# Relocating the router's per-token rank columns and reworking the overflow-block path of the expert stage on the Pool, PE and Vector engines

A Trainium2 kernel in raw Bass, reviewed for correctness before it was run.

## The reference

~~~python
import math
import jax, jax.numpy as jnp
from jax import lax
import numpy as np
D_MODEL = 1024
BATCH = 1
SEQ = 128
DEPTH = 1
DEC_BATCH = 1
DEC_SEQ = 512
PAST_LEN = 128
GRID_W = 64
CONV_W = 512
CONV_K = 3
RET_HEADS = 4
RET_DK = 128
RET_DV = 128
RET_W = RET_HEADS * RET_DV
MIX_W = CONV_W + RET_W
IN_COLS = 3 * CONV_W + 2 * RET_HEADS * RET_DK + 2 * RET_W
CHUNK = 128
N_GROUPS = 4
EXPERTS_PER_GROUP = 8
N_EXPERTS = N_GROUPS * EXPERTS_PER_GROUP
TOP_K_INNER = 2
D_EXPERT = 256
ROPE_BASE = 10000.0
EPS = 1e-6
kernel_name = "hybrid_conv_retention_hmoe_diffusion_step"
def rmsnorm(x, g):
    xf = x.astype(jnp.float32)
    r = xf * lax.rsqrt(jnp.mean(xf * xf, axis=-1, keepdims=True) + EPS)
    return (r * g.astype(jnp.float32)).astype(x.dtype)
def modulation(cvec, w, b, dtype):
    h = jax.nn.silu(cvec.astype(jnp.float32)) @ w.astype(jnp.float32) + b.astype(jnp.float32)
    h = h.reshape(cvec.shape[0], 1, 6 * D_MODEL).astype(dtype)
    return jnp.split(h, 6, axis=-1)
def conv3(u, w):
    pad = [(0, 0)] * (u.ndim - 2) + [(1, 1), (0, 0)]
    up = jnp.pad(u, pad)
    return w[0] * up[..., :-2, :] + w[1] * up[..., 1:-1, :] + w[2] * up[..., 2:, :]
def grid_rope(L):
    pos = jnp.arange(L)
    row = (pos // GRID_W).astype(jnp.float32)
    col = (pos % GRID_W).astype(jnp.float32)
    n_pairs = RET_DK // 4
    freqs = ROPE_BASE ** (-(jnp.arange(n_pairs, dtype=jnp.float32) * 2.0 / (RET_DK // 2)))
    ang = jnp.concatenate([row[:, None] * freqs, col[:, None] * freqs], axis=-1)
    return jnp.cos(ang), jnp.sin(ang)
def apply_rope(x, cos, sin):
    xe = x[..., 0::2]
    xo = x[..., 1::2]
    return jnp.stack([xe * cos - xo * sin, xe * sin + xo * cos], axis=-1).reshape(x.shape)
def retention_chunked(q, k, v, log_gamma, s0):
    Bsz, H, L, dk = q.shape
    dv = v.shape[-1]
    n = L // CHUNK
    def to_chunks(t):
        return jnp.moveaxis(t.reshape(Bsz, H, n, CHUNK, t.shape[-1]), 2, 0)
    qs, ks, vs = to_chunks(q), to_chunks(k), to_chunks(v)
    idx = jnp.arange(CHUNK, dtype=jnp.float32)
    diff = idx[:, None] - idx[None, :]
    causal = diff >= 0
    lg = log_gamma[:, None, None]
    decay_mask = jnp.where(causal, jnp.exp(jnp.where(causal, diff, 0.0) * lg), 0.0)
    q_decay = jnp.exp((idx + 1.0)[None, :] * log_gamma[:, None])[..., None]
    k_decay = jnp.exp((CHUNK - 1.0 - idx)[None, :] * log_gamma[:, None])[..., None]
    chunk_decay = jnp.exp(CHUNK * log_gamma)[:, None, None]
    def step(S, inp):
        qc, kc, vc = inp
        scores = jnp.einsum('bhid,bhjd->bhij', qc, kc) * decay_mask
        inner = jnp.einsum('bhij,bhje->bhie', scores, vc)
        cross = jnp.einsum('bhid,bhde->bhie', qc * q_decay, S)
        S_new = S * chunk_decay + jnp.einsum('bhjd,bhje->bhde', kc * k_decay, vc)
        return S_new, inner + cross
    S_final, out = lax.scan(step, s0, (qs, ks, vs))
    out = jnp.moveaxis(out, 0, 2).reshape(Bsz, H, L, dv)
    return out, S_final
def mixer(xn, w_in, conv_w, w_out, a_fwd, a_bwd, s_f0, s_b0, is_grid):
    Bsz, L, _ = xn.shape
    proj = xn @ w_in
    qk_w = RET_HEADS * RET_DK
    cuts = [CONV_W, 2 * CONV_W, 3 * CONV_W, 3 * CONV_W + qk_w, 3 * CONV_W + 2 * qk_w, 3 * CONV_W + 2 * qk_w + RET_W]
    gb, gc, h, q, k, v, g = jnp.split(proj, cuts, axis=-1)
    u = gc * h
    if is_grid:
        rows = L // GRID_W
        conv = conv3(u.reshape(Bsz, rows, GRID_W, CONV_W), conv_w).reshape(Bsz, L, CONV_W)
    else:
        conv = conv3(u, conv_w)
    y_conv = gb * conv
    def heads(t, d):
        return t.reshape(Bsz, L, RET_HEADS, d).transpose(0, 2, 1, 3).astype(jnp.float32)
    qh = heads(q, RET_DK)
    kh = heads(k, RET_DK) * (RET_DK ** -0.5)
    vh = heads(v, RET_DV)
    if is_grid:
        cos, sin = grid_rope(L)
        qh = apply_rope(qh, cos, sin)
        kh = apply_rope(kh, cos, sin)
    lg_f = jnp.log1p(-jnp.exp(a_fwd.astype(jnp.float32)))
    lg_b = jnp.log1p(-jnp.exp(a_bwd.astype(jnp.float32)))
    o_f, s_f = retention_chunked(qh, kh, vh, lg_f, s_f0.astype(jnp.float32))
    flip = lambda t: jnp.flip(t, axis=2)
    o_b, s_b = retention_chunked(flip(qh), flip(kh), flip(vh), lg_b, s_b0.astype(jnp.float32))
    o = o_f + flip(o_b)
    o = o * lax.rsqrt(jnp.mean(o * o, axis=-1, keepdims=True) + EPS)
    o = o.transpose(0, 2, 1, 3).reshape(Bsz, L, RET_W).astype(xn.dtype)
    y_ret = jax.nn.silu(g) * o
    out = jnp.concatenate([y_conv, y_ret], axis=-1) @ w_out
    return out, s_f, s_b
def hier_moe(xn, w_rg, b_rg, w_re, b_re, w1, w3, w2):
    Bsz, L, D = xn.shape
    t = xn.reshape(-1, D)
    T = t.shape[0]
    lg_group = (t @ w_rg).astype(jnp.float32) + b_rg.astype(jnp.float32)
    p_group = jax.nn.softmax(lg_group, axis=-1)
    gidx = jnp.argmax(lg_group, axis=-1)
    p_sel = jnp.take_along_axis(p_group, gidx[:, None], axis=-1)[:, 0]
    lg_exp = ((t @ w_re).astype(jnp.float32) + b_re.astype(jnp.float32)).reshape(T, N_GROUPS, EXPERTS_PER_GROUP)
    lg_in = jnp.take_along_axis(lg_exp, gidx[:, None, None], axis=1)[:, 0]
    topv, topi = lax.top_k(lg_in, TOP_K_INNER)
    w_sel = jax.nn.softmax(topv, axis=-1) * p_sel[:, None]
    eidx = gidx[:, None] * EXPERTS_PER_GROUP + topi
    gates = jnp.sum(jax.nn.one_hot(eidx, N_EXPERTS, dtype=jnp.float32) * w_sel[..., None], axis=1)
    gates = gates.astype(t.dtype)
    def expert_step(acc, inp):
        w1e, w3e, w2e, ge = inp
        hid = jax.nn.silu(t @ w1e) * (t @ w3e)
        return acc + ge[:, None] * (hid @ w2e), None
    acc, _ = lax.scan(expert_step, jnp.zeros_like(t), (w1, w3, w2, gates.T))
    return acc.reshape(Bsz, L, D)
def block(x, mod, s_f0, s_b0, is_grid, p):
    (norm_mix_g, norm_ffn_g, w_in, conv_w, a_fwd, a_bwd, w_out,
     w_rg, b_rg, w_re, b_re, w1, w3, w2) = p
    sh1, sc1, g1, sh2, sc2, g2 = mod
    xn = rmsnorm(x, norm_mix_g) * (1 + sc1) + sh1
    m, s_f, s_b = mixer(xn, w_in, conv_w, w_out, a_fwd, a_bwd, s_f0, s_b0, is_grid)
    x = x + g1 * m
    xn = rmsnorm(x, norm_ffn_g) * (1 + sc2) + sh2
    x = x + g2 * hier_moe(xn, w_rg, b_rg, w_re, b_re, w1, w3, w2)
    return x, s_f, s_b
def setup_inputs(seed: int = 0) -> dict:
    key = jax.random.key(seed)
    ks = jax.random.split(key, 24)
    f32 = jnp.float32
    nrm = lambda k, shape, s: jax.random.normal(k, shape, f32) * s
    base_decay = jnp.linspace(math.log(1.0 / 32.0), math.log(1.0 / 512.0), RET_HEADS, dtype=f32)
    st_shape = (DEC_BATCH, DEPTH, RET_HEADS, RET_DK, RET_DV)
    return {
        "x_prompt": nrm(ks[0], (BATCH, SEQ, D_MODEL), 1.0),
        "x_sample": nrm(ks[1], (DEC_BATCH, DEC_SEQ, D_MODEL), 1.0),
        "state_ret_fwd": nrm(ks[2], st_shape, 0.5),
        "state_ret_bwd": nrm(ks[3], st_shape, 0.5),
        "c": nrm(ks[4], (DEC_BATCH, D_MODEL), 1.0),
        "c_ctx": nrm(ks[5], (D_MODEL,), 1.0),
        "norm_mix_g": 1.0 + nrm(ks[6], (DEPTH, D_MODEL), 0.02),
        "norm_ffn_g": 1.0 + nrm(ks[7], (DEPTH, D_MODEL), 0.02),
        "w_ada": nrm(ks[8], (DEPTH, D_MODEL, 6 * D_MODEL), 0.5 * D_MODEL ** -0.5),
        "b_ada": nrm(ks[9], (DEPTH, 6 * D_MODEL), 0.02),
        "w_in": nrm(ks[10], (DEPTH, D_MODEL, IN_COLS), D_MODEL ** -0.5),
        "conv_w": nrm(ks[11], (DEPTH, CONV_K, CONV_W), CONV_K ** -0.5),
        "ret_decay_fwd": base_decay[None, :] + nrm(ks[12], (DEPTH, RET_HEADS), 0.01),
        "ret_decay_bwd": base_decay[None, :] + nrm(ks[13], (DEPTH, RET_HEADS), 0.01),
        "w_out": nrm(ks[14], (DEPTH, MIX_W, D_MODEL), MIX_W ** -0.5),
        "w_router_group": nrm(ks[15], (DEPTH, D_MODEL, N_GROUPS), D_MODEL ** -0.5),
        "b_router_group": nrm(ks[16], (DEPTH, N_GROUPS), 0.01),
        "w_router_expert": nrm(ks[17], (DEPTH, D_MODEL, N_EXPERTS), D_MODEL ** -0.5),
        "b_router_expert": nrm(ks[18], (DEPTH, N_EXPERTS), 0.01),
        "w_gate_e": nrm(ks[19], (DEPTH, N_EXPERTS, D_MODEL, D_EXPERT), D_MODEL ** -0.5),
        "w_up_e": nrm(ks[20], (DEPTH, N_EXPERTS, D_MODEL, D_EXPERT), D_MODEL ** -0.5),
        "w_down_e": nrm(ks[21], (DEPTH, N_EXPERTS, D_EXPERT, D_MODEL), D_EXPERT ** -0.5),
        "final_norm_g": 1.0 + nrm(ks[22], (D_MODEL,), 0.02),
    }
def reference(x_prompt, x_sample, state_ret_fwd, state_ret_bwd, c, c_ctx,
              norm_mix_g, norm_ffn_g, w_ada, b_ada, w_in, conv_w,
              ret_decay_fwd, ret_decay_bwd, w_out,
              w_router_group, b_router_group, w_router_expert, b_router_expert,
              w_gate_e, w_up_e, w_down_e, final_norm_g):
    xp = x_prompt
    xs = x_sample
    new_f = []
    new_b = []
    for l in range(DEPTH):
        p = (norm_mix_g[l], norm_ffn_g[l], w_in[l], conv_w[l], ret_decay_fwd[l], ret_decay_bwd[l], w_out[l],
             w_router_group[l], b_router_group[l], w_router_expert[l], b_router_expert[l],
             w_gate_e[l], w_up_e[l], w_down_e[l])
        mod_ctx = modulation(c_ctx[None, :], w_ada[l], b_ada[l], xp.dtype)
        mod_lat = modulation(c, w_ada[l], b_ada[l], xs.dtype)
        zeros = jnp.zeros((xp.shape[0], RET_HEADS, RET_DK, RET_DV), jnp.float32)
        xp, s_f, s_b = block(xp, mod_ctx, zeros, zeros, False, p)
        xs, _, _ = block(xs, mod_lat, state_ret_fwd[:, l], state_ret_bwd[:, l], True, p)
        new_f.append(s_f)
        new_b.append(s_b)
    y_prompt = rmsnorm(xp, final_norm_g)
    y_sample = rmsnorm(xs, final_norm_g)
    new_state_ret_fwd = jnp.stack(new_f, axis=1).astype(x_prompt.dtype)
    new_state_ret_bwd = jnp.stack(new_b, axis=1).astype(x_prompt.dtype)
    return (y_prompt, y_sample, new_state_ret_fwd, new_state_ret_bwd)
_drawn_inputs = setup_inputs
def setup_inputs(seed=0):
    import zlib
    import numpy as np
    out = dict(_drawn_inputs(seed))
    spreads = {}
    factors = {'state_ret_fwd': 3.157,
     'state_ret_bwd': 3.066,
     'norm_ffn_g': 4.75,
     'b_router_group': 8.0,
     'b_router_expert': 8.0,
     'final_norm_g': 2.825}
    for name, (base, spread) in spreads.items():
        noise = np.random.default_rng([zlib.crc32(name.encode()), seed]).standard_normal(out[name].shape)
        drawn = base * np.exp(spread * noise) if base else spread * noise
        out[name] = __import__('jax').numpy.asarray(drawn.astype(out[name].dtype))
    for name, factor in factors.items():
        out[name] = (out[name] * factor).astype(out[name].dtype)
    return out
~~~

## The kernel before

This version failed with a data race:

~~~text
RaceCondition: Single-core race (core 0)
WRITE(arena_d) without proper synchronization with prior op READ(arena_d) which is PE instruction #1532, but this WRITE is only synchronized with PE instructions through #1528.
Prior Instruction I-3137 :  PE Matmult out=[dt.float32@bank0_set:[[512, 128], [1, 512]]] in=[dt.float32@ring_set+7680:[[24576, 128], [1, 512]], dt.float32@arena_d_set+2432:[[2560, 128], [1, 128]]] start_tensor_calc=False stop_tensor_calc=False tile_size=(128, 128) tile_position=(0, 0) 
Current Instruction I-4947 : DVE TensorReduce wait:S[dve_step]>=121 out=[dt.float32@arena_d_set+2512:[[2560, 128], [1, 1]]] in=[dt.float32@arena_d_set+200:[[2560, 128], [1, 32]]] op=AluOpType.add axis=AxisListType.X  update:S[dve_step]++1
~~~

Parts that the change does not touch are left out, as marked.

~~~python
from contextlib import ExitStack
import numpy as np
import concourse.bass as bass
from concourse import mybir
P = 128
D = 1024
KT = D // P
NT = 5
TOK = NT * P
LAT = TOK - P
GRID_W = 64
CB = 4
HEADS = 4
DH = 128
W = HEADS * DH
SL = 512
EXPERTS = 32
GROUPS = 4
PER_GROUP = 8
DE = 256
BLK = 64
OVB = 22
MAX_SPLIT = TOK // BLK - 1
OV_ROW0 = EXPERTS * BLK
PAIRS = EXPERTS // 2
ROWS = OV_ROW0 + OVB * BLK
EPS = 1e-6
NSLOT = 4
SLOT = KT * 2 * DE + 2 * D
ADA_FIRST = 4
ADA_ALL = 12
N_IN = 7
IN_ORDER = (1, 2, 0, 3, 4, 5, 6)
FIRST_EXPERT_ITEM = ADA_ALL + N_IN + 2
POOL_SUMS = (1, 2, 3)
X_TURNS = ((0, 1), (2, 3), (4,), ())
MOD_TURNS = ((4, 5), (6, 7), (8, 9), (10,), (11,))
FAR = 65536
QUARTER = SL // 4
PIECE = KT * QUARTER
PIECES = 4 * N_IN
CONV_PIECES = 12
HALF_TOK = TOK // 2
SLOTS = (3, 0, 1, 2) + (0, 1, 2, 0, 1, 2, 0) + (1, 2, 0, 3, 1, 2, 0, 3) + (1, 2)
E_SLOTS = (0, 3, 1, 2)
CHOICE = (640, 1280)
RANK = 256
BEFORE = 1920
BOTH = 1440
F32 = mybir.dt.float32
F32R = mybir.dt.float32r
I32 = mybir.dt.int32
ALU = mybir.AluOpType
ACT = mybir.ActivationFunctionType
X = mybir.AxisListType.X
CONSTS = {}
def const_table():
    i = np.arange(P, dtype=np.float64)
    parts = {}
    parts["ident"] = np.eye(P)
    parts["before"] = (i[:, None] < i[None, :]) * 1.0
    parts["ones"] = np.ones((P, 1))
    parts["sel_pair"] = np.stack([i % 32 == 0, i % 32 == 1], 1) * 1.0
    bias = np.zeros((P, ADA_ALL, 32))
    for s in range(ADA_ALL):
        bias[s, s, 0:2] = 1.0
    parts["sel_bias"] = bias.reshape(P, -1)
    parts["k_pos"] = np.stack([P - 1 - i, i], 1)
    bc = lambda row: np.repeat(np.asarray(row, np.float64).reshape(1, -1), P, 0)
    parts["desc_group"] = bc(GROUPS - np.arange(GROUPS))
    parts["desc_inner"] = bc(PER_GROUP - np.arange(PER_GROUP))
    parts["splits"] = bc(BLK * (1 + np.arange(MAX_SPLIT)))
    parts["block_row"] = bc(BLK * np.arange(EXPERTS))
    parts["ov_index"] = bc(np.arange(OVB))
    parts["slot_index"] = bc(np.arange(BLK))
    parts["token_tag"] = np.arange(NT)[None, :] * P + i[:, None] + 1
    early = {}
    early["fwd_gap"] = np.maximum(i[None, :] - i[:, None], 0)
    early["bwd_gap"] = np.maximum(i[:, None] - i[None, :], 0)
    early["fwd_on"] = (i[None, :] >= i[:, None]) * 1.0
    early["bwd_on"] = (i[:, None] >= i[None, :]) * 1.0
    early["q_pos_f"] = bc(i + 1)
    early["q_pos_b"] = bc(P - i)
    pos = np.arange(LAT)
    pairs = DH // 4
    freqs = (10000.0 ** (-(np.arange(pairs, dtype=np.float32) * 2.0 / (DH // 2)))).astype(np.float32)
    ang = np.concatenate([(pos // GRID_W).astype(np.float32)[:, None] * freqs,
                          (pos % GRID_W).astype(np.float32)[:, None] * freqs], -1)
    cos, sin = np.cos(ang.astype(np.float64)), np.sin(ang.astype(np.float64))
    c2 = np.repeat(cos, 2, 1)
    s2 = np.stack([-sin, sin], -1).reshape(LAT, DH)
    chunked = lambda a: a.reshape(LAT // P, P, DH).transpose(1, 0, 2).reshape(P, -1)
    rope = np.concatenate([chunked(c2), chunked(s2)], 1)
    at = 0
# ... lines 95 to 98 left out
    for name, a in early.items():
        CONSTS[name] = (at, at + a.shape[1])
        at += a.shape[1]
    pack = lambda d: np.ascontiguousarray(np.concatenate(list(d.values()), 1).astype(np.float32))
    return pack(parts), pack(early), np.ascontiguousarray(rope.astype(np.float32))
def layer(nc, a, y_prompt, y_sample, new_f, new_b):
    kept_w = a["c_kept"].shape[1]
    early_w = a["c_early"].shape[1]
    xn2_rows = nc.dram_tensor("expert_in_rows", (TOK, D), F32, kind="Internal").ap()
    mod_rows = nc.dram_tensor("mod_rows", (4, 2, D), F32, kind="Internal").ap()
    y_rows = nc.dram_tensor("expert_out_rows", (ROWS, D), F32, kind="Internal").ap()
    with ExitStack() as ctx:
        def sb(name, shape, dt=F32):
            return ctx.enter_context(nc.sbuf_tensor(name, shape, dt))
        def sem(name):
            return ctx.enter_context(nc.semaphore(name))
        bank = [ctx.enter_context(nc.psum_tensor(f"bank{b}", [P, SL], F32)) for b in range(8)]
# ... lines 116 to 189 left out
        def tagged(t, j):
            lo = 128 + EXPERTS * (2 * t + j)
            return b_ada_all[:, lo:lo + EXPERTS]
        hit_ov = arena_a[:, 1024:1024 + 2 * NT * BLK].rearrange("p (n s) -> p n s", n=2 * NT)
        tagged_ov = arena_a[:, 1024 + 2 * NT * BLK:1024 + 2 * NT * (BLK + OVB)].rearrange("p (n b) -> p n b", n=2 * NT)
        xe = arena_c[:, 0:2048].rearrange("p (b n) -> p b n", b=2)
        xeT = arena_b[:, 0:2048].rearrange("p (b k s) -> p b k s", b=2, k=KT)
# ... lines 197 to 199 left out
        ysb = arena_b[:, 8192:9216].rearrange("p (b n) -> p b n", b=2)
        posi = sb("posi", [P, NT, 2], I32)
        idx = sb("idx", [P, PAIRS], I32)
        idx_ov = sb("idx_ov", [P, OVB // 2], I32)
        wsel = sb("wsel", [P, NT, 2])
        ov_tab = sb("ov_tab", [P, OVB + 1], I32)
        flat = ring[:, :, :].rearrange("p s n -> p (s n)")
        got = flat[:, 0:2 * NT * D].rearrange("p (t j n) -> p t j n", t=NT, j=2)
        outb = flat[:, 2 * NT * D:(2 * NT + 2) * D].rearrange("p (b n) -> p b n", b=2)
        sq7 = flat[:, (2 * NT + 2) * D:(2 * NT + 3) * D]
# ... lines 210 to 229 left out
        kd_ready, st_mm, st_ready, new_out = sem("kd_ready"), sem("st_mm"), sem("st_ready"), sem("new_out")
        qkT_mm, kT_ev, qT_ev, sc_mm, sm_ready, o_mm = (sem(n) for n in (
            "qkT_mm", "kT_ev", "qT_ev", "sc_mm", "sm_ready", "o_mm"))
        osq_done, oms_done, oroot_done, yr_ready, yT_mm, yT_ev = (sem(n) for n in (
            "osq_done", "oms_done", "oroot_done", "yr_ready", "yT_mm", "yT_ev"))
        wout_mm, x1_ready = sem("wout_mm"), sem("x1_ready")
        ssq2_done, ms2_done, root2_done, xn2_ready, xn2T_mm, xn2T_ev, rt_mm, lg_ready = (sem(n) for n in (
            "ssq2_done", "ms2_done", "root2_done", "xn2_ready", "xn2T_mm", "xn2T_ev", "rt_mm", "lg_ready"))
        exp_in, exp_out, chosen, rank_mm, placed, routed, xs_out = (sem(n) for n in (
            "exp_in", "exp_out", "chosen", "rank_mm", "placed", "routed", "xs_out"))
        slot_mm, idx_ready, ov_slot_mm, idx_ov_ready = (sem(n) for n in ("slot_mm", "idx_ready", "ov_slot_mm", "idx_ov_ready"))
        xe_in = [sem("xe_in0"), sem("xe_in1")]
        xe_mm, xe_ready, gu_mm, silu_done, hid_done, ht_mm, ht_ready, down_mm, y_ev = (sem(n) for n in (
            "xe_mm", "xe_ready", "gu_mm", "silu_done", "hid_done", "ht_mm", "ht_ready", "down_mm", "y_ev"))
        y_out = [sem("y_out0"), sem("y_out1")]
        y_all = sem("y_all")
        got_in = [sem(f"got_in{t}") for t in range(NT)]
        part0_ready = sem("part0_ready")
        x2_ready = [sem(f"x2_ready{t}") for t in range(NT)]
        gated, ssq3_done, ms3_done, root3_done, out_ready = (sem(n) for n in (
            "gated", "ssq3_done", "ms3_done", "root3_done", "out_ready"))
        stored = [sem("stored0"), sem("stored1")]
        step = sem("dve_step")
        ada_v = a["w_ada"][0].rearrange("(p k) n -> p k n", k=KT)
        win_v = a["w_in"][0].rearrange("(p k) n -> p k n", k=KT)
        wout_v = a["w_out"][0].rearrange("(k p) n -> p k n", p=P)
        items = ([("ada", s) for s in range(ADA_FIRST)] + [("in", s) for s in range(N_IN)]
                 + [("ada", s) for s in range(ADA_FIRST, ADA_ALL)] + [("out", s) for s in range(2)])
        assert len(items) == FIRST_EXPERT_ITEM
        def proj_groups(n):
            return CB * min(n, 3) + NT * max(n - 3, 0)
        def st_bank(n):
            return 2 if n < 5 else 4
        def slot_of(item):
            return SLOTS[item]
        def landed(eng, item):
            eng.wait_ge(ring_in[slot_of(item)], 16 * SLOTS[:item + 1].count(SLOTS[item]))
        def wide(item):
            return ring[:, slot_of(item), 0:KT * SL].rearrange("p (k n) -> p k n", k=KT)
        early_uses = [SLOTS.count(s) for s in range(NSLOT)]
        e_slot = E_SLOTS
        def bank_of(n):
            return bank[(4 + n) % 8]
        def used_up(eng, piece):
            if piece < CONV_PIECES:
                eng.wait_ge(proj_mm, piece + 1)
            elif piece % 4 == 3:
                eng.wait_ge(proj_mm, proj_groups(piece // 4 + 1))
            else:
                eng.wait_ge(quarter_mm, (piece - CONV_PIECES) // 4 * 3 + piece % 4 + 1)
        def piece_of(w, piece):
            j = piece % 4
            if piece < CONV_PIECES:
                return w[:, :, QUARTER * j:QUARTER * j + QUARTER]
            return w[:, 2 * j:2 * j + 2, :]
        def as_piece(buf, piece):
            return buf[:, :].rearrange("p (k n) -> p k n", k=KT if piece < CONV_PIECES else 2)
        def w_gate(s):
            return ring[:, s, 0:KT * DE].rearrange("p (k n) -> p k n", k=KT)
        def w_up(s):
            return ring[:, s, KT * DE:2 * KT * DE].rearrange("p (k n) -> p k n", k=KT)
        def w_down(s):
            return ring[:, s, 2 * KT * DE:SLOT].rearrange("p (h n) -> p h n", h=2)
        def released(eng, slot, item):
            before = [n for n in range(item) if SLOTS[n] == slot]
            if not before:
                return
            kind, s = items[before[-1]]
            if slot == 3 and len(before) == 1:
                eng.wait_ge(proj_mm, proj_groups(N_IN))
            elif kind == "ada":
# ... lines 301 to 307 left out
        def _(sp):
# ... lines 309 to 318 left out
            for n, (kind, s) in enumerate(items):
# ... lines 320 to 324 left out
                else:
                    src = wout_v[:, :, SL * s:SL * s + SL]
                sp.dma_start(wide(n), src).then_inc(ring_in[slot_of(n)], 16)
            sp.wait_ge(new_out, 32)
            sp.wait_ge(mod_out, 16 * 4)
# ... lines 330 to 342 left out
            with sp.If(count > 0):
                with sp.Fori(0, count) as m:
                    for j in range(2):
# ... lines 346 to 348 left out
                        expert_weights(e_slot[j], gv[ex].rearrange("e p k n -> (e p) k n"),
                                       uv[ex].rearrange("e p k n -> (e p) k n"),
                                       dv[ex].rearrange("e p h n -> (e p) h n"))
            sp.wait_ge(y_out[0], count * 32 + 16 * EXPERTS)
            sp.wait_ge(y_out[1], count * 32 + 16 * EXPERTS)
            sp.sem_inc(y_all, 1)
            for t in range(NT):
# ... lines 356 to 361 left out
        def _(pool):
# ... lines 363 to 409 left out
            def gather_rows(p_, column):
                pool.indirect_dma_start(xe[:, p_, :], None, xn2_rows, bass.IndirectOffsetOnAxis(ap=column, axis=0),
                                        bounds_check=TOK - 1, oob_is_err=False).then_inc(xe_in[p_], 16)
            pool.wait_ge(xs_out, 16 * NT)
            pool.wait_ge(ssq2_done, NT)
            pool.wait_ge(xn2_ready, NT)
            pool.wait_ge(idx_ready, 1)
            for q_ in range(PAIRS):
                if q_ >= 2:
                    pool.wait_ge(xe_mm, 2 * (q_ - 1))
                gather_rows(q_ % 2, idx[:, q_:q_ + 1])
            pool.dma_start(g_fin, a["final_norm_g"].partition_broadcast(P)).then_inc(gfin_in, 16)
            pool.wait_ge(routed, 1)
            count = pool.value_load(ov_tab[0:1, OVB:OVB + 1], min_val=0, max_val=OVB // 2 - 1)
            with pool.If(count > 0):
                pool.wait_ge(idx_ov_ready, 1)
                for m in range(OVB // 2 - 1):
                    with pool.If(count > m):
                        pool.wait_ge(xe_mm, 2 * PAIRS + 2 * m)
                        gather_rows(0, idx_ov[:, m:m + 1])
                pool.wait_ge(idx_ov_ready, 1)
            pool.wait_ge(y_all, 1)
            for t in range(NT):
                for j in range(2):
                    pool.indirect_dma_start(got[:, t, j, :], None, y_rows,
                                            bass.IndirectOffsetOnAxis(ap=posi[:, t, j:j + 1], axis=0)).then_inc(got_in[t], 16)
            for n, t in enumerate(POOL_SUMS):
                pool.wait_ge(gated, n + 1)
                pool.tensor_tensor(x[:, t, :], x[:, t, :], got[:, t, 0, :], ALU.add).then_inc(x2_ready[t], 1)
        @block.scalar
        def _(act):
            act.dma_start(decay[:, 0, 0:4], a["ret_decay_fwd"].partition_broadcast(P)).then_inc(decay_in, 16)
            act.dma_start(decay[:, 0, 4:8], a["ret_decay_bwd"].partition_broadcast(P)).then_inc(decay_in, 16)
            act.dma_start(early, a["c_early"]).then_inc(decay_in, 16)
            act.wait_ge(c_in, 16 * 3)
            act.wait_ge(cs_zero, 1)
            for s in range(2):
                act.activation(cs[:, :, s], cvec[:, s, :], ACT.Silu).then_inc(cs_ready, 1)
            act.wait_ge(x_in, 32)
            for t in range(NT):
                if t >= 2:
# ... lines 451 to 614 left out
            def first_part(t):
                act.wait_ge(got_in[t], 32)
                act.activation(got[:, t, 0, :], got[:, t, 0, :], ACT.Copy, scale=wsel[:, t, 0:1]).then_inc(part0_ready, 1)
            act.wait_ge(routed, 1)
            first_part(0)
# ... lines 620 to 630 left out
        def _(pe):
# ... lines 632 to 816 left out
            def slots(t):
                pe.wait_ge(placed, t + 1)
                cols = slice(64 + PAIRS * t, 64 + PAIRS * t + PAIRS)
                for j in range(2):
                    mine = tagged(t, j).rearrange("p (e two) -> p two e", two=2)
                    for half in range(2):
                        last = pe.matmul(bank[7][BLK * half:BLK * half + BLK, cols], hit(t, j), mine[:, half, :],
                                         start=(j == 0), stop=(j == 1))
                last.then_inc(slot_mm, 1)
# ... lines 826 to 836 left out
                    slots(t - 3)
                if t >= 2:
                    ranks(t - 2)
            router_T(NT - 1)
            slots(NT - 3)
            ranks(NT - 2)
            router(NT - 1)
            slots(NT - 2)
            ranks(NT - 1)
            slots(NT - 1)
            def rows_T(p_, tiles):
                for kt in tiles:
                    last = pe.transpose(bank[kt // 4][:, P * (kt % 4):P * (kt % 4) + P], xe[:, p_, P * kt:P * kt + P], ident)
                    if kt % 4 == 3:
                        last.then_inc(xe_mm, 1)
            def gate_up(s, p_, pair):
                for kt in range(KT):
                    lhs = xeT[:, pair, kt, BLK * p_:BLK * p_ + BLK]
                    pe.matmul(bank[2 + p_][0:BLK, 0:DE], lhs, w_gate(s)[:, kt, :], start=(kt == 0), stop=(kt == KT - 1))
                    last = pe.matmul(bank[2 + p_][BLK:2 * BLK, 0:DE], lhs, w_up(s)[:, kt, :],
                                     start=(kt == 0), stop=(kt == KT - 1))
                last.then_inc(gu_mm, 1)
            def hidden_T(p_):
                for c in range(2):
                    last = pe.transpose(bank[4 + p_][:, BLK * c:BLK * c + BLK], hid[0:BLK, p_, P * c:P * c + P],
                                        ident[0:BLK, 0:BLK])
                last.then_inc(ht_mm, 1)
            def down(s, p_):
                for c in range(2):
                    for half in range(2):
                        last = pe.matmul(bank[6 + p_][BLK * half:BLK * half + BLK, :], hidT[:, p_, c, :],
                                         w_down(s)[:, c, SL * half:SL * half + SL], start=(c == 0), stop=(c == 1))
                last.then_inc(down_mm, 1)
            pe.wait_ge(xe_in[0], 16)
            rows_T(0, range(KT))
            for n in range(EXPERTS):
                s, p_, pair = e_slot[n % NSLOT], n % 2, (n // 2) % 2
                pe.wait_ge(ring_in[s], 16 * early_uses[s] + 48 * (n // NSLOT + 1))
                pe.wait_ge(xe_ready, 2 * (n // 2) + 2)
                if n >= 2:
                    pe.wait_ge(hid_done, n - 1)
                gate_up(s, p_, pair)
                more = n // 2 + 1 < PAIRS
                if more:
                    pe.wait_ge(xe_in[1 - pair], 16 * ((n // 2 + 1) // 2 + 1))
                    rows_T(1 - pair, range(4 * p_, 4 * p_ + 3))
                pe.wait_ge(hid_done, n + 1)
                if more:
                    rows_T(1 - pair, range(4 * p_ + 3, 4 * p_ + 4))
                hidden_T(p_)
                pe.wait_ge(ht_ready, n + 1)
                if n >= 2:
                    pe.wait_ge(y_ev, n - 1)
                down(s, p_)
            pe.wait_ge(routed, 1)
            count = pe.value_load(ov_tab[0:1, OVB:OVB + 1], min_val=0, max_val=OVB // 2 - 1)
            with pe.If(count > 0):
                pe.wait_ge(ht_ready, EXPERTS)
                for n in range(2 * NT):
                    mine = tagged_ov[:, n, :].rearrange("p (m two) -> p two m", two=2)
                    for half in range(2):
                        last = pe.matmul(bank[4][BLK * half:BLK * half + BLK, 0:OVB // 2], hit_ov[:, n, :], mine[:, half, :],
                                         start=(n == 0), stop=(n == 2 * NT - 1))
                last.then_inc(ov_slot_mm, 1)
                pe.wait_ge(idx_ov_ready, 1)
                with pe.Fori(0, count) as m:
                    pe.wait_ge(xe_in[0], m * 16 + 16 * (PAIRS // 2 + 1))
                    rows_T(0, range(KT))
                    pe.wait_ge(xe_ready, m * 2 + (2 * PAIRS + 2))
                    for j in range(2):
                        s = e_slot[j]
                        pe.wait_ge(ring_in[s], m * 48 + (16 * early_uses[s] + 48 * (EXPERTS // NSLOT + 1)))
                        pe.wait_ge(hid_done, m * 2 + (EXPERTS - 1 + j))
                        gate_up(s, j, 0)
                        pe.wait_ge(hid_done, m * 2 + (EXPERTS + 1 + j))
                        hidden_T(j)
                        pe.wait_ge(ht_ready, m * 2 + (EXPERTS + 1 + j))
                        pe.wait_ge(y_ev, m * 2 + (EXPERTS - 1 + j))
                        down(s, j)
        @block.vector
        def _(dve):
            steps = [0]
            def then(ins):
                steps[0] += 1
                ins.then_inc(step, 1)
                dve.wait_ge(step, steps[0])
            def tt(out, in0, in1, op):
                return dve.tensor_tensor(out, in0, in1, op)
            dve.memset(cs[:, :, :], 0.0).then_inc(cs_zero, 1)
            dve.wait_ge(ssq_done, NT)
            dve.tensor_scalar(stat[:, 1, :], stat[:, 0, :], 1.0 / D, EPS, ALU.mult, ALU.add).then_inc(ms_done, 1)
            dve.wait_ge(root_done, 1)
            dve.reciprocal(stat[:, 3, :], stat[:, 2, :]).then_inc(rstd_done, 1)
            for s in range(ADA_FIRST):
# ... lines 931 to 939 left out
            dve.wait_ge(g_mix_in, 16)
            pair = lambda b: bank[b][:, 0:2 * KT].rearrange("p (k s) -> p k s", s=2)
            dve.tensor_copy(shift[:, :, :], pair(2)).then_inc(col_ready, 1)
            dve.scalar_tensor_tensor(out=scale[:, :, :], in0=pair(3), scalar=1.0,
                                     in1=g_mix[:, :].rearrange("p (k a) -> p k a", a=1).broadcast_to([P, KT, 2]),
                                     op0=ALU.add, op1=ALU.mult).then_inc(col_ready, 1)
# ... lines 946 to 958 left out
            then(dve.tensor_scalar(decay[:, 4, :], decay[:, 2, :], -1.0, 1.0, ALU.mult, ALU.add))
            then(dve.tensor_scalar(decay[:, 5, :], decay[:, 4, :], 0.0, None, ALU.is_equal))
            then(tt(decay[:, 4, :], decay[:, 4, :], decay[:, 5, :], ALU.add))
            then(dve.reciprocal(decay[:, 4, :], decay[:, 4, :]))
# ... lines 963 to 967 left out
            def heads_of(row):
                return row.rearrange("p (a n) -> p a n", a=1).broadcast_to([P, HEADS, P])
            then(tt(mask[:, :, :], decay_tmp[:, 0], heads_of(e("fwd_on")), ALU.mult))
            then(tt(decay_tmp[:, 1], decay_tmp[:, 1], heads_of(e("bwd_on")), ALU.mult))
# ... lines 972 to 1079 left out
            def second_norm(t):
# ... lines 1081 to 1086 left out
                side = min(t, 1)
                as_qk = lambda r: r.rearrange("p (q k) -> p q k", q=P)
                dst = xn2[t].rearrange("p (k q) -> p q k", q=P)
                then(dve.scalar_tensor_tensor(out=dst, in0=as_qk(x[:, t, :]), scalar=stat[:, 3, t:t + 1],
                                              in1=as_qk(rows[2][:, side, :]), op0=ALU.mult, op1=ALU.mult))
                tt(dst, dst, as_qk(rows[1][:, side, :]), ALU.add).then_inc(xn2_ready, 1)
            def over(ap, n):
                return ap.rearrange("p (t a) -> p t a", a=1).broadcast_to([P, ap.shape[1], n])
            def row_over(ap, n):
                return ap.rearrange("p (a m) -> p a m", a=1).broadcast_to([P, n, ap.shape[1]])
            eq4, eq8, top = rt[:, 100:104], rt[:, 104:112], rt[:, 112:113]
            ohg, oh1, oh2 = rt[:, 116:120], rt[:, 120:128], rt[:, 128:136]
            inner, inner2 = rt[:, 136:144], rt[:, 144:152]
            best = lambda j, t: rt[:, 160 + 5 * j + t:161 + 5 * j + t]
            choice = lambda j, t: rt[:, CHOICE[j] + 32 * t:CHOICE[j] + 32 * t + 32]
            both = lambda t: rt[:, BOTH + 32 * (t % 2):BOTH + 32 * (t % 2) + 32]
            rank = lambda t: rt[:, RANK + 32 * t:RANK + 32 * t + 32]
            before = lambda t: rt[:, BEFORE + 32 * t:BEFORE + 32 * t + 32]
            spread = rt[:, 200:232].rearrange("p (g j) -> p g j", g=GROUPS)
            ranked = lambda t, j: rt[:, 2510 + 2 * t + j:2511 + 2 * t + j]
            def first_max(values, desc, best, out):
                n = [P, values.shape[1]]
                tmp = eq4 if n[1] == GROUPS else eq8
                then(dve.tensor_reduce(best, values, X, ALU.max))
                then(dve.scalar_tensor_tensor(out=tmp, in0=values, scalar=best, in1=desc, op0=ALU.is_equal, op1=ALU.mult))
                then(dve.tensor_reduce(top, tmp, X, ALU.max))
                then(tt(out, tmp, top.broadcast_to(n), ALU.is_equal))
            def choose(t):
                dve.wait_ge(rt_mm, t + 1)
                tt(logits[:, t, :], bank[6][:, 0:GROUPS + EXPERTS], b_router[:, :], ALU.add).then_inc(lg_ready, 1)
                dve.wait_ge(lg_ready, t + 1)
                lgg, lge = logits[:, t, 0:GROUPS], logits[:, t, GROUPS:]
                first_max(lgg, k("desc_group"), best(0, t), ohg)
                tt(rt[:, 20 + 4 * t:24 + 4 * t], lgg, best(0, t).broadcast_to([P, GROUPS]), ALU.subtract)
                then(tt(spread, lge.rearrange("p (g j) -> p g j", g=GROUPS), over(ohg, PER_GROUP), ALU.mult))
# ... lines 1122 to 1129 left out
            def place(t):
# ... lines 1131 to 1133 left out
                for j in range(2):
                    then(tt(spread.rearrange("p g j -> p (g j)"), choice(j, t), rank(t), ALU.mult))
                    then(dve.tensor_reduce(ranked(t, j), spread.rearrange("p g j -> p (g j)"), X, ALU.add))
                    dve.tensor_scalar(hit(t, j), k("slot_index"), ranked(t, j), None, ALU.is_equal)
                    last = dve.tensor_scalar(tagged(t, j), choice(j, t), k("token_tag")[:, t:t + 1], None, ALU.mult)
                last.then_inc(placed, 1)
            for t in range(NT):
# ... lines 1141 to 1162 left out
            def row_table():
                dve.wait_ge(slot_mm, NT)
                token, none = rt[:, 2522:2538], rt[:, 2538:2554]
                then(dve.tensor_reduce(token, bank[7][:, 64:64 + PAIRS * NT].rearrange("p (t q) -> p q t", t=NT), X, ALU.add))
                then(dve.tensor_scalar(none, token, 0.0, float(FAR), ALU.is_equal, ALU.mult))
                dve.scalar_tensor_tensor(out=idx[:, :], in0=token, scalar=-1.0, in1=none, op0=ALU.add,
                                         op1=ALU.add).then_inc(idx_ready, 1)
            def rows_evacuate(pair, half):
                dve.tensor_copy(xeT[:, pair, 4 * half:4 * half + 4, :],
                                bank[half][:, :].rearrange("p (k s) -> p k s", k=4)).then_inc(xe_ready, 1)
            def hidden(p_):
                tt(hid[0:BLK, p_, :].rearrange("p (c q) -> p q c", c=2),
                   sgate[BLK:2 * BLK, p_, :].rearrange("p (q c) -> p q c", c=2),
                   bank[2 + p_][BLK:2 * BLK, 0:DE].rearrange("p (q c) -> p q c", c=2), ALU.mult).then_inc(hid_done, 1)
            flat2 = lambda lo: rt[:, lo:lo + NT * EXPERTS]
            te = lambda r: r.rearrange("p (t e) -> p t e", t=NT)
            nov, jump = rt[:, 1824:1856], rt[:, 1856:1888]
            run = [rt[:, 1728:1776], rt[:, 1776:1824]]
# ... lines 1181 to 1183 left out
            start2 = rt[:, 2450:2460].rearrange("p (t j) -> p t j", j=2)
            per = lambda lo: rt[:, lo:lo + 2 * NT]
            def overflow_counts():
                grid = rt[:, BOTH:BOTH + EXPERTS * MAX_SPLIT].rearrange("p (e m) -> p e m", e=EXPERTS)
# ... lines 1188 to 1198 left out
                    then(dve.tensor_reduce(start2[:, :, j], te(scratch), X, ALU.add))
            def result_rows():
                beyond, row = rt[:, 2112:2272], flat2(RANK)
                then(dve.tensor_scalar(jump, jump, float(BLK), float(OV_ROW0 - BLK), ALU.mult, ALU.add))
                then(tt(jump, jump, k("block_row"), ALU.subtract))
                then(dve.tensor_scalar(beyond, row, float(BLK), None, ALU.is_ge))
                then(tt(te(row), te(row), row_over(k("block_row"), NT), ALU.add))
                then(tt(te(scratch), te(beyond), row_over(jump, NT), ALU.mult))
                then(tt(row, row, scratch, ALU.add))
                for j in range(2):
                    sel = flat2(CHOICE[j])
                    then(tt(sel, sel, row, ALU.mult))
                    then(dve.tensor_reduce(pos2[:, :, j], te(sel), X, ALU.add))
                then(dve.tensor_copy(posi[:, :, :], pos2))
            def overflow_slots():
                mine, past, place_in, block_no = rt[:, 2510:2520], per(1100), per(1110), per(1120)
                grid = rt[:, 1130:1130 + 2 * NT * MAX_SPLIT].rearrange("p (n m) -> p n m", m=MAX_SPLIT)
                dve.wait_ge(xs_out, 16 * NT)
                then(tt(grid, over(mine, MAX_SPLIT), row_over(k("splits"), 2 * NT), ALU.is_ge))
                then(dve.tensor_reduce(past, grid, X, ALU.add))
                then(dve.scalar_tensor_tensor(out=place_in, in0=past, scalar=float(-BLK), in1=mine, op0=ALU.mult, op1=ALU.add))
                then(dve.scalar_tensor_tensor(out=block_no, in0=rt[:, 2450:2460], scalar=-1.0, in1=past, op0=ALU.add, op1=ALU.add))
                then(dve.tensor_scalar(past, past, 0.0, float(-FAR), ALU.is_equal, ALU.mult))
                then(tt(block_no, block_no, past, ALU.add))
                then(tt(hit_ov, row_over(k("slot_index"), 2 * NT), over(place_in, BLK), ALU.is_equal))
                then(tt(tagged_ov, row_over(k("ov_index"), 2 * NT), over(block_no, OVB), ALU.is_equal))
                then(tt(tagged_ov.rearrange("p (t j) b -> p t (j b)", t=NT), tagged_ov.rearrange("p (t j) b -> p t (j b)", t=NT),
                        over(k("token_tag"), 2 * OVB), ALU.mult))
            def weights():
                dve.wait_ge(exp_out, 1)
                gsum, e21, w = rt[:, 0:5], rt[:, 65:70], rt[:, 5:10]
                then(dve.tensor_reduce(gsum, rt[:, 40:60].rearrange("p (t g) -> p t g", t=NT), X, ALU.add))
                then(dve.tensor_scalar(w, e21, 1.0, None, ALU.add))
                then(tt(w, w, gsum, ALU.mult))
                then(dve.reciprocal(w, w))
                then(dve.tensor_copy(wsel[:, :, 0], w))
                then(tt(wsel[:, :, 1], w, e21, ALU.mult))
            def block_table():
                tab = rt[:, 2464:2465 + OVB]
                own = rt[:, 500:500 + OVB * EXPERTS].rearrange("p (b e) -> p b e", b=OVB)
                then(tt(own, row_over(ends, OVB), over(k("ov_index"), EXPERTS), ALU.is_le))
                then(dve.tensor_reduce(tab[:, 0:OVB], own, X, ALU.add))
                then(dve.tensor_scalar(tab[:, 0:OVB], tab[:, 0:OVB], float(EXPERTS - 1), None, ALU.min))
                pair_on = rt[:, 2490:2490 + OVB // 2]
                then(tt(pair_on, k("ov_index").rearrange("p (m two) -> p m two", two=2)[:, :, 0],
                        ends[:, EXPERTS - 1:EXPERTS].broadcast_to([P, OVB // 2]), ALU.is_lt))
                then(dve.tensor_reduce(tab[:, OVB:OVB + 1], pair_on, X, ALU.add))
                dve.tensor_copy(ov_tab[:, :], tab).then_inc(routed, 1)
            row_table()
# ... lines 1248 to 1251 left out
            for n in range(EXPERTS):
# ... lines 1253 to 1256 left out
                    rows_evacuate((n // 2 + 1) % 2, n % 2)
                if n == 0:
                    overflow_counts()
                elif n == 1:
                    result_rows()
                elif n == 2:
                    overflow_slots()
                elif n == 3:
                    weights()
                elif n == 4:
                    block_table()
            count = dve.value_load(ov_tab[0:1, OVB:OVB + 1], min_val=0, max_val=OVB // 2 - 1)
            with dve.If(count > 0):
                dve.wait_ge(ov_slot_mm, 1)
                token, none = rt[:, 0:OVB // 2], rt[:, 16:16 + OVB // 2]
                then(dve.tensor_copy(token, bank[4][:, 0:OVB // 2]))
                then(dve.tensor_scalar(none, token, 0.0, float(FAR), ALU.is_equal, ALU.mult))
                dve.scalar_tensor_tensor(out=idx_ov[:, :], in0=token, scalar=-1.0, in1=none, op0=ALU.add,
                                         op1=ALU.add).then_inc(idx_ov_ready, 1)
                with dve.Fori(0, count) as m:
                    for half in range(2):
                        dve.wait_ge(xe_mm, m * 2 + (2 * PAIRS + 1 + half))
                        rows_evacuate(0, half)
                    for j in range(2):
                        dve.wait_ge(silu_done, m * 2 + (EXPERTS + 1 + j))
                        hidden(j)
            dve.wait_ge(gfin_in, 16)
            dve.wait_ge(rows_in[3], 16)
            dve.wait_ge(routed, 1)
            def combine(t):
                g0, g1 = got[:, t, 0, :], got[:, t, 1, :]
                dve.wait_ge(got_in[t], 32)
                dve.wait_ge(part0_ready, t + 1)
                then(dve.scalar_tensor_tensor(out=g0, in0=g1, scalar=wsel[:, t, 1:2], in1=g0, op0=ALU.mult, op1=ALU.add))
                if t in POOL_SUMS:
                    tt(g0, g0, rows[3][:, min(t, 1), :], ALU.mult).then_inc(gated, 1)
                else:
                    then(tt(g0, g0, rows[3][:, min(t, 1), :], ALU.mult))
                    tt(x[:, t, :], x[:, t, :], g0, ALU.add).then_inc(x2_ready[t], 1)
# ... lines 1296 to 1311 left out
_OUTS = [((1, P, D), "float32"), ((1, LAT, D), "float32"), ((1, 1, HEADS, DH, DH), "float32"),
         ((1, 1, HEADS, DH, DH), "float32")]
_INS = ["x_prompt", "x_sample", "state_ret_fwd", "state_ret_bwd", "c", "c_ctx", "norm_mix_g", "norm_ffn_g", "w_ada",
        "b_ada", "w_in", "conv_w", "ret_decay_fwd", "ret_decay_bwd", "w_out", "w_router_group", "b_router_group",
        "w_router_expert", "b_router_expert", "w_gate_e", "w_up_e", "w_down_e", "final_norm_g"]
def kernel(**inputs):
# ... lines 1318 to 1322 left out
    arrays["in_c_kept"], arrays["in_c_early"], arrays["in_c_rope"] = kept, early, rope
    nc = bacc.Bacc("TRN2", target_bir_lowering=False, num_devices=1)
    a = {n[3:]: nc.dram_tensor(n, v.shape, mybir.dt.from_np(v.dtype), kind="ExternalInput").ap() for n, v in arrays.items()}
    outs = [nc.dram_tensor(f"out_{i}", s, mybir.dt.from_np(np.dtype(d)), kind="ExternalOutput").ap()
# ... lines 1327 to 1331 left out
~~~

## The change

The change moves the per-token rank columns in `rt` to a part of `arena_d` that the output projection has already finished reading. It keeps the conditional overflow code from disturbing the unconditional path. The Vector steps inside the `If` get their own counter. The result gather is split into a full gather that runs only when overflow blocks exist and a bounded one over the always-written rows. The PE overflow loop now issues both gate/up products first and waits for `hid_done` one matmul before each hidden transpose.

~~~diff
--- before.py
+++ after.py
@@ -46,8 +46,9 @@
 CHOICE = (640, 1280)
 RANK = 256
 BEFORE = 1920
 BOTH = 1440
+RANKED = 808
 F32 = mybir.dt.float32
 F32R = mybir.dt.float32r
 I32 = mybir.dt.int32
 ALU = mybir.AluOpType
@@ -241,9 +242,9 @@
         xe_in = [sem("xe_in0"), sem("xe_in1")]
         xe_mm, xe_ready, gu_mm, silu_done, hid_done, ht_mm, ht_ready, down_mm, y_ev = (sem(n) for n in (
             "xe_mm", "xe_ready", "gu_mm", "silu_done", "hid_done", "ht_mm", "ht_ready", "down_mm", "y_ev"))
         y_out = [sem("y_out0"), sem("y_out1")]
-        y_all = sem("y_all")
+        y_all, ov_got, ov_step = sem("y_all"), sem("ov_got"), sem("ov_step")
         got_in = [sem(f"got_in{t}") for t in range(NT)]
         part0_ready = sem("part0_ready")
         x2_ready = [sem(f"x2_ready{t}") for t in range(NT)]
         gated, ssq3_done, ms3_done, root3_done, out_ready = (sem(n) for n in (
@@ -427,13 +428,20 @@
                     with pool.If(count > m):
                         pool.wait_ge(xe_mm, 2 * PAIRS + 2 * m)
                         gather_rows(0, idx_ov[:, m:m + 1])
                 pool.wait_ge(idx_ov_ready, 1)
+            def result_rows_in(t, j, src, last_row):
+                return pool.indirect_dma_start(got[:, t, j, :], None, src, bass.IndirectOffsetOnAxis(ap=posi[:, t, j:j + 1], axis=0),
+                                               bounds_check=last_row, oob_is_err=False)
             pool.wait_ge(y_all, 1)
+            with pool.If(count > 0):
+                for t in range(NT):
+                    for j in range(2):
+                        result_rows_in(t, j, y_rows, ROWS - 1).then_inc(ov_got, 16)
+                pool.wait_ge(ov_got, 16 * 2 * NT)
             for t in range(NT):
                 for j in range(2):
-                    pool.indirect_dma_start(got[:, t, j, :], None, y_rows,
-                                            bass.IndirectOffsetOnAxis(ap=posi[:, t, j:j + 1], axis=0)).then_inc(got_in[t], 16)
+                    result_rows_in(t, j, y_rows[0:OV_ROW0, :], OV_ROW0 - 1).then_inc(got_in[t], 16)
             for n, t in enumerate(POOL_SUMS):
                 pool.wait_ge(gated, n + 1)
                 pool.tensor_tensor(x[:, t, :], x[:, t, :], got[:, t, 0, :], ALU.add).then_inc(x2_ready[t], 1)
         @block.scalar
@@ -848,23 +856,27 @@
                 for kt in tiles:
                     last = pe.transpose(bank[kt // 4][:, P * (kt % 4):P * (kt % 4) + P], xe[:, p_, P * kt:P * kt + P], ident)
                     if kt % 4 == 3:
                         last.then_inc(xe_mm, 1)
-            def gate_up(s, p_, pair):
+            def gate_up(s, p_, pair, hid_before=None):
                 for kt in range(KT):
                     lhs = xeT[:, pair, kt, BLK * p_:BLK * p_ + BLK]
                     pe.matmul(bank[2 + p_][0:BLK, 0:DE], lhs, w_gate(s)[:, kt, :], start=(kt == 0), stop=(kt == KT - 1))
+                    if hid_before is not None and kt == KT - 1:
+                        pe.wait_ge(hid_done, hid_before)
                     last = pe.matmul(bank[2 + p_][BLK:2 * BLK, 0:DE], lhs, w_up(s)[:, kt, :],
                                      start=(kt == 0), stop=(kt == KT - 1))
                 last.then_inc(gu_mm, 1)
             def hidden_T(p_):
                 for c in range(2):
                     last = pe.transpose(bank[4 + p_][:, BLK * c:BLK * c + BLK], hid[0:BLK, p_, P * c:P * c + P],
                                         ident[0:BLK, 0:BLK])
                 last.then_inc(ht_mm, 1)
-            def down(s, p_):
+            def down(s, p_, hid_next=None):
                 for c in range(2):
                     for half in range(2):
+                        if hid_next is not None and c == 1 and half == 1:
+                            pe.wait_ge(hid_done, hid_next)
                         last = pe.matmul(bank[6 + p_][BLK * half:BLK * half + BLK, :], hidT[:, p_, c, :],
                                          w_down(s)[:, c, SL * half:SL * half + SL], start=(c == 0), stop=(c == 1))
                 last.then_inc(down_mm, 1)
             pe.wait_ge(xe_in[0], 16)
@@ -905,15 +917,14 @@
                     pe.wait_ge(xe_ready, m * 2 + (2 * PAIRS + 2))
                     for j in range(2):
                         s = e_slot[j]
                         pe.wait_ge(ring_in[s], m * 48 + (16 * early_uses[s] + 48 * (EXPERTS // NSLOT + 1)))
-                        pe.wait_ge(hid_done, m * 2 + (EXPERTS - 1 + j))
-                        gate_up(s, j, 0)
-                        pe.wait_ge(hid_done, m * 2 + (EXPERTS + 1 + j))
+                        gate_up(s, j, 0, None if j == 0 else m * 2 + (EXPERTS + 1))
+                    for j in range(2):
                         hidden_T(j)
                         pe.wait_ge(ht_ready, m * 2 + (EXPERTS + 1 + j))
                         pe.wait_ge(y_ev, m * 2 + (EXPERTS - 1 + j))
-                        down(s, j)
+                        down(e_slot[j], j, m * 2 + (EXPERTS + 2) if j == 0 else None)
         @block.vector
         def _(dve):
             steps = [0]
             def then(ins):
@@ -1102,9 +1113,9 @@
             both = lambda t: rt[:, BOTH + 32 * (t % 2):BOTH + 32 * (t % 2) + 32]
             rank = lambda t: rt[:, RANK + 32 * t:RANK + 32 * t + 32]
             before = lambda t: rt[:, BEFORE + 32 * t:BEFORE + 32 * t + 32]
             spread = rt[:, 200:232].rearrange("p (g j) -> p g j", g=GROUPS)
-            ranked = lambda t, j: rt[:, 2510 + 2 * t + j:2511 + 2 * t + j]
+            ranked = lambda t, j: rt[:, RANKED + 2 * t + j:RANKED + 2 * t + j + 1]
             def first_max(values, desc, best, out):
                 n = [P, values.shape[1]]
                 tmp = eq4 if n[1] == GROUPS else eq8
                 then(dve.tensor_reduce(best, values, X, ALU.max))
@@ -1210,9 +1221,9 @@
                     then(tt(sel, sel, row, ALU.mult))
                     then(dve.tensor_reduce(pos2[:, :, j], te(sel), X, ALU.add))
                 then(dve.tensor_copy(posi[:, :, :], pos2))
             def overflow_slots():
-                mine, past, place_in, block_no = rt[:, 2510:2520], per(1100), per(1110), per(1120)
+                mine, past, place_in, block_no = rt[:, RANKED:RANKED + 2 * NT], per(1100), per(1110), per(1120)
                 grid = rt[:, 1130:1130 + 2 * NT * MAX_SPLIT].rearrange("p (n m) -> p n m", m=MAX_SPLIT)
                 dve.wait_ge(xs_out, 16 * NT)
                 then(tt(grid, over(mine, MAX_SPLIT), row_over(k("splits"), 2 * NT), ALU.is_ge))
                 then(dve.tensor_reduce(past, grid, X, ALU.add))
@@ -1268,10 +1279,12 @@
             count = dve.value_load(ov_tab[0:1, OVB:OVB + 1], min_val=0, max_val=OVB // 2 - 1)
             with dve.If(count > 0):
                 dve.wait_ge(ov_slot_mm, 1)
                 token, none = rt[:, 0:OVB // 2], rt[:, 16:16 + OVB // 2]
-                then(dve.tensor_copy(token, bank[4][:, 0:OVB // 2]))
-                then(dve.tensor_scalar(none, token, 0.0, float(FAR), ALU.is_equal, ALU.mult))
+                dve.tensor_copy(token, bank[4][:, 0:OVB // 2]).then_inc(ov_step, 1)
+                dve.wait_ge(ov_step, 1)
+                dve.tensor_scalar(none, token, 0.0, float(FAR), ALU.is_equal, ALU.mult).then_inc(ov_step, 1)
+                dve.wait_ge(ov_step, 2)
                 dve.scalar_tensor_tensor(out=idx_ov[:, :], in0=token, scalar=-1.0, in1=none, op0=ALU.add,
                                          op1=ALU.add).then_inc(idx_ov_ready, 1)
                 with dve.Fori(0, count) as m:
                     for half in range(2):
~~~

## The check

The check is the build for the chip, then a run in the instruction-level simulator with its race detector on. The run must end, and the outputs must be finite and agree with the reference within bounds. The ways it can end:

A. it passes
B. a data race: two accesses to the same memory (SBUF, PSUM or DRAM) that nothing orders, a PSUM bank conflict among them
C. a semaphore race: a wait that different increments can meet, or an increment or clear that is not ordered with a wait and can change what the wait sees
D. deadlock or hang: instructions wait on each other for ever, whether the build finds the cycle, the simulator stops, or the run times out
E. NaN or inf turns up in an output or on the way
F. wrong values: finite, but they differ from the reference by more than the check allows
G. a read of memory that was never written or still holds another tile's data, or an access out of bounds
H. the build refuses the kernel: no space, an operand or instruction that the hardware rules do not allow, or a check of the builder such as low-precision accumulation
I. the chip stops the program with an error

## The review, before the run

**Rank columns, the reported race.** The PE read was `arena_d+2432`, 128 wide. 2432 = 3·640 + 4·128, so the projection's stationary operand is laid out as four blocks of 640 token columns. Token tile 4 owns 512–639, 1152–1279, 1792–1919 and 2432–2559. The old columns 2510–2519 lay inside the last of these.

`RANKED = 808` gives 808–817, inside tile 1's 768–895. `place(0)` consumes `ranks(0)`, which the PE issues at `t >= 2`. Tile 1's projection should be over by then, assuming it comes first in the elided loop head. `choose(0)` already writes tile 1 columns (`oh2`, `spread`, `both`), and the failed run passed those.

**Overlap inside `rt`.**
- `choice(0, 4)` ends at 799, and `choice(1, 0)` starts at 1280.
- `per(1100)` and the grid of `overflow_slots` cover 1100–1219.
- `own` covers 500–1203, but it is written at `n == 4`, after `overflow_slots` reads the ranks at `n == 2`.
- `scratch`, `pos2` and `ends` are defined in elided lines. An overlap there would corrupt only overflow placement.
- `row_table` still writes 2522–2553, but after `slot_mm >= NT`, which follows every projection matmul.

**Vector step counts.** The old `then(...)` calls under `dve.If(count > 0)` advanced `steps[0]` at build time even when skipped. Later waits in `combine` would then have been two short. `ov_step` removes this: increments 1 and 2 against waits 1 and 2, once. No other `then` remains in the conditional part.

**Result gather.** `ov_got` receives 10 DMAs × 16 = 160 against a wait for `16 * 2 * NT` = 160. That wait orders the two writes of `got`.
- The second gather skips rows at or above 2048 (`oob_is_err=False`) and leaves the first gather's data in place.
- With `count == 0` every `posi` is below 2048, and those rows are fully written by the 32 experts. Unwritten overflow rows are never in the second gather's source.
- `got_in[t]` still reaches 32 exactly once.
- `posi` is ordered by `routed`. Ring reuse is ordered by `y_out`, then `y_all`.

**PE overflow loop.**
- Bank 2 reuse at trip m is covered by the previous trip's wait for `hid_done` ≥ 2(m−1)+34, and at m=0 by the main loop's 32.
- `hidden_T(0)` needs 2m+33, waited inside `gate_up(1)`. `hidden_T(1)` needs 2m+34, waited inside `down(0)`.
- The `ht_ready` and `y_ev` waits are unchanged. `hid` and `xeT` reuse stays ordered through `gu_mm` and `silu_done`.
- A wait in mid-accumulation is harmless, because no other group starts in that bank and those quadrants.

**Least trusted place.** `down(0)` now cannot finish until hidden(1) exists, so ScalarE must run silu(1) before it waits for `down_mm` of block 0. ScalarE's overflow loop is elided and unchanged. If it evacuates y(0) before silu(1), the engines deadlock, but only when `count > 0`.

The load averages 1280/32 = 40 rows per expert, with a spread of about 7. Shared biases are small beside logits of scale about 5. Passing 64 rows is then roughly a 3.5-sigma event per expert, so this path most likely does not run.

**Main path.**
- `xe_in`, `xe_mm` and `xe_ready` counts agree over 16 pairs.
- Vector's `value_load` of `ov_tab` has no direct wait on `routed`. The chain `hid_done` → PE → `gu_mm` → `silu_done` orders it after the write at `n == 4`.
- The slot matmuls in bank 7 start per 64-partition half, and each half closes before the next group on its own quadrants starts. By the Trainium skill's PSUM page, a start clears bits only on the quadrants written.

**Build and numerics.** There are two more semaphores, no new SBUF, and the same indirect-DMA form as `gather_rows`. Arithmetic is unchanged. The residual risk is expert-stage code that the failed run never reached.

A 54, B 13, C 3, D 12, E 2, F 8, G 5, H 2, I 1.

Forecast: A

## The result

The version passed the check.

## Why

The earlier run shows one thing that had to change. Its message sets a PE read of 128 columns from `arena_d` 2432 against a Vector write at 2512. The old address was `2510 + 2 * t + j`, so 2512 is `ranked(1, 0)`: the `tensor_reduce` in `place(1)`, j = 0, whose input at 200 is `spread`. With blocks of 640 token columns, 2432 = 3·640 + 4·128, so the matmul was reading token tile 4. The other operand, `ring` + 7680, is slot 1 (6144) plus 3·512, which fits the fourth row block of the first `out` item. The write was synchronized with PE only through #1528, and the read was #1532.

**Rank columns.** `RANKED = 808` puts all ten at 808–817. That lies within 640 + 128 to 640 + 255, columns of tile 1. `place(0)` needs rank results that PE issues from `t >= 2` on, after the projection of tile 1 if that comes first in the left-out loop head. `choose(0)` already writes `spread` at 200–231, also tile 1 columns, and the failed run reported nothing there. The passing run, with the detector on, confirms that the new place is ordered. An address in 1152–1279 or 1792–1919 would have stayed in a tile 4 block and kept the hazard.

**Later use of 808–817.** `own` covers 500–1203, but `block_table()` runs at `n == 4`. `overflow_slots()` has read the ranks at `n == 2`, on the same engine and through `then`. With those two turns swapped, the ranks would be overwritten, and by the printed lines only overflow placement would suffer.

**Vector step count.** `then` raises `steps[0]` while the program is being built, whether or not the `If` body executes. Two such calls in a skipped body would leave `step` two below every later wait. Vector would stop at the first `then` in `combine`, since only Vector raises `step`. `ov_step` closes this with increments to 1 and 2 against waits for 1 and 2. The failed run stopped before this point, so that hang is read from the code; not run.

**Result gather.** Ten gathers of 16 make 160, which is what `pool.wait_ge(ov_got, 16 * 2 * NT)` asks for, so the two writers of `got` cannot overlap. The second gather adds 2·16 = 32 to each `got_in[t]`, which matches the readers' waits. Its source ends with row 2047 and it skips indices from 2048 up, so overflow rows fetched by the first gather stay in place. A bound of `OV_ROW0 - 1` on the first gather as well would lose those rows.

**PE overflow loop.** `gate_up` for j = 1 waits for `hid_done` 2m + 33, which needs from PE the `gu_mm` of j = 0, already raised. `down` for j = 0 waits for 2m + 34, which needs the `gu_mm` of j = 1, raised before it. Bank 2 in the next trip is free because of that 2m + 34; in the first trip, because the main loop waited for 32.

**Not settled.** Nothing printed gives `count`. If it was 0, the first gather, `ov_step` and the whole PE overflow loop were skipped, and the pass says nothing about them. The Vector loop shows no evacuation of `hidden_T` or `down`, and the Trainium skill's page "PSUM — Partial Sum Buffer" rules out Pool, so that work falls to ScalarE in left-out lines. The new PE order holds only if ScalarE does the second Silu before it waits for the first `down_mm`. It is also open why the race was reported at 2512, when `place(0)` wrote 2510 and 2511 in the same block.

## On a chip

The routing picks winners by comparing logits that depend on Silu and on the norms' ScalarE roots. The Trainium skill's page "ScalarE: Activation LUTs" says that the engine approximates such functions with tables built to an error budget, a loose one for Sqrt, so a near tie could fall the other way than in the reference. That the chip's indirect DMA leaves a destination row untouched when its index is past the bound rests on nothing shown.

## The review in hindsight

The forecast was right. The deciding step was to read the race message as a layout: "2432 = 3·640 + 4·128". From that it placed the old columns in tile 4 and 808–817 in tile 1. It then tied the new place to columns that Vector was already writing in the failed run without a report.

It also named a sound place to trust least. The new wait inside `down` for j = 0 depends on a ScalarE order in lines that are left out, and the review said that this matters only when `count > 0`.

Two small flaws remain. "Later waits in `combine` would then have been two short" has the sides reversed: the counter would be two short of the waits, and the outcome would be a hang, which it did not name. The argument that overflow "most likely does not run" gives a rate per expert but does not carry it over 32 experts, and no run shows the count. The chance for D depended in part on that estimate.

## What to carry to other kernels

When a race report names scratch memory laid over an operand that is still being read, turn the reported offset into the reader's block and tile. Then look for a new place in columns whose reads a semaphore orders before the write, and check that order; the move from 2510 to 808 went to a tile that is read earlier. Check as well who reuses the new columns later. Where a change also edits a conditional path, find out whether the passing run took that path before counting the pass as evidence for it.
